# A change to a kernel

A Trainium2 kernel in raw Bass. Each change is traced through the code before it is run; then its result is given, and at the end why.

## The inputs

From the reference program:

~~~python
D_MODEL = 1024
BATCH = 1
SEQ = 512
DEPTH = 1
CHUNK = 64
EPS = 1e-6
NEG_INF = -1e30
CONV_CH = 512
CONV_K = 31
N_Q_HEADS = 8
N_KV_HEADS = 2
HEAD_DIM = 64
Q_GROUP = N_Q_HEADS // N_KV_HEADS
ATTN_WIDTH = N_Q_HEADS * HEAD_DIM
KV_WIDTH = N_KV_HEADS * HEAD_DIM
WINDOW = 128
WINDOW_CHUNKS = WINDOW // CHUNK
BAND = WINDOW_CHUNKS * CHUNK
N_BRANCH = 2
OFF_CONV = 0
OFF_Q = OFF_CONV + 2 * CONV_CH
OFF_K = OFF_Q + ATTN_WIDTH
OFF_V = OFF_K + KV_WIDTH
OFF_GATE = OFF_V + KV_WIDTH
IN_COLS = OFF_GATE + N_BRANCH * D_MODEL
PEER_HEADS = 8
PEER_NKEYS = 128
PEER_N = PEER_NKEYS * PEER_NKEYS
PEER_QDIM = 256
PEER_HALF = PEER_QDIM // 2
PEER_TOPK = 16
PEER_BLOCK = 128
N_MOD = 6
kernel_name = "hybrid_conv_swa_peer_block"
_drawn_inputs = setup_inputs
def setup_inputs(seed: int = 0) -> dict:
    key = jax.random.key(seed)
    ks = jax.random.split(key, 24)
    f32 = jnp.float32
    nrm = lambda k, shape, sc: jax.random.normal(k, shape, f32) * sc
    return {
        "x": nrm(ks[0], (BATCH, SEQ, D_MODEL), 1.0),
        "c": nrm(ks[1], (BATCH, D_MODEL), 1.0),
        "w_ada": nrm(ks[2], (DEPTH, D_MODEL, N_MOD * D_MODEL), D_MODEL ** -0.5),
        "b_ada": nrm(ks[3], (DEPTH, N_MOD * D_MODEL), 0.02),
        "g_norm1": 1.0 + nrm(ks[4], (DEPTH, D_MODEL), 0.02),
        "w_in": nrm(ks[5], (DEPTH, D_MODEL, IN_COLS), D_MODEL ** -0.5),
        "w_dw": nrm(ks[6], (DEPTH, CONV_K, CONV_CH), CONV_K ** -0.5),
        "b_dw": nrm(ks[7], (DEPTH, CONV_CH), 0.02),
        "ln_g": 1.0 + nrm(ks[8], (DEPTH, CONV_CH), 0.02),
        "ln_b": nrm(ks[9], (DEPTH, CONV_CH), 0.02),
        "w_conv_out": nrm(ks[10], (DEPTH, CONV_CH, D_MODEL), CONV_CH ** -0.5),
        "w_attn_out": nrm(ks[11], (DEPTH, ATTN_WIDTH, D_MODEL), ATTN_WIDTH ** -0.5),
        "attn_sinks": nrm(ks[12], (DEPTH, N_Q_HEADS), 0.5),
        "w_out": nrm(ks[13], (DEPTH, D_MODEL, D_MODEL), D_MODEL ** -0.5),
        "g_norm2": 1.0 + nrm(ks[14], (DEPTH, D_MODEL), 0.02),
        "w_pq": nrm(ks[15], (DEPTH, D_MODEL, PEER_HEADS * PEER_QDIM), D_MODEL ** -0.5),
        "sub_keys": nrm(ks[16], (DEPTH, PEER_HEADS, 2, PEER_NKEYS, PEER_HALF), PEER_HALF ** -0.5),
        "peer_u": nrm(ks[17], (DEPTH, PEER_N, D_MODEL), D_MODEL ** -0.5),
        "peer_v": nrm(ks[18], (DEPTH, PEER_N, D_MODEL), PEER_TOPK ** -0.5),
        "g_final": 1.0 + nrm(ks[19], (D_MODEL,), 0.02),
    }
def setup_inputs(seed=0):
    import zlib
    import numpy as np
    out = dict(_drawn_inputs(seed))
    spreads = {}
    factors = {'b_ada': 2.745,
     'g_norm1': 5.462,
     'b_dw': 6.081,
     'ln_g': 27.589,
     'ln_b': 27.118,
     'attn_sinks': 8.0,
     'g_norm2': 16.569,
     'g_final': 7.839}
    for name, (base, spread) in spreads.items():
        noise = np.random.default_rng([zlib.crc32(name.encode()), seed]).standard_normal(out[name].shape)
        drawn = base * np.exp(spread * noise) if base else spread * noise
        out[name] = jnp.asarray(drawn.astype(out[name].dtype))
    for name, factor in factors.items():
        out[name] = (out[name] * factor).astype(out[name].dtype)
    return out
~~~

## The kernel

This version passes the check below. Parts that the changes do not touch are left out, as marked.

~~~python
import math
import numpy as np
import concourse.bass as bass
from concourse import mybir
from contextlib import ExitStack
P = 128
D = 1024
T = 512
KT = D // P
TB = T // P
CT = 4
TAPS = 31
TAPS_BEFORE = 11
HEADS = 8
HD = 64
PAIRS = HEADS // 2
KEYS = 256
PH = 8
NK = 128
TOPK = 16
SLOTS = PH * TOPK
ROWBUF = 8
EPS = 1e-6
DB = TB - 1
DT = DB * P
XT = NK
HT = 32
PIECES = DT // HT
PRING = 3
EARLY = XT // 8
BODY = 16
LATE = BODY - BODY // 8
TURNS = XT // BODY
R_CONV, R_GATE, R_PROJ, R_WOUT, R_PQ, ROUNDS = 0, 1, 3, 4, 5, 7
MODS = 6
CAND = 65
N_RMS1 = 0
N_CONV = 1
N_QKV = N_CONV + 2 * CT
N_LN = N_QKV + 6
N_PROJ = N_LN + 2
N_WOUT = N_PROJ + 2 * KT - 4
N_RMS2 = N_WOUT + KT
N_PQ = N_RMS2 + 1
N_LIST = N_PQ + 2 * PH
BANKS = 4
def build(nc, stream, wada, wqkv, skT, xT, cols, rows, biasd, identd, puT, pu, pv, gmat, hsave, out):
    f32, f32r, i32, u32 = mybir.dt.float32, mybir.dt.float32r, mybir.dt.int32, mybir.dt.uint32
    ALU, ACT, AX = mybir.AluOpType, mybir.ActivationFunctionType, mybir.AxisListType
    NEG = -3.0e38
    with ExitStack() as ctx:
        def sb(name, shape, dt=f32):
            return ctx.enter_context(nc.sbuf_tensor(name, shape, dt))
        def sem(name):
            return ctx.enter_context(nc.semaphore(name))
        big = sb("big", [P, 4 * D * 4])
        wring = big[:, 0:8 * D].rearrange("p (s j k c) -> p s j k c", s=4, j=2, k=KT)
        hT = big[:, 8 * D:12 * D].rearrange("p (k t) -> p k t", k=KT)
        nT = big[:, 12 * D:16 * D].rearrange("p (k t) -> p k t", k=KT)
        mid = sb("mid", [P, 6 * D])
        qkvw = mid[:, :].rearrange("p (j k c) -> p j k c", j=6, k=KT)
        low = sb("low", [P, 4 * D])
        skw = low[:, 0:2 * D].rearrange("p (h n) -> p h n", n=NK)
        bias = low[:, 2 * D:4 * D].rearrange("p (h k) -> p h k", k=KEYS)
        aring = low[:, :].rearrange("p (s c) -> p s c", s=4)
        colv = sb("colv", [P, 208])
        rowv = sb("rowv", [P, HEADS + D])
        ident = sb("ident", [P, P])
        ones = sb("ones", [P, P])
        eps = sb("eps", [P, 1])
        cond = sb("cond", [P, KT])
        mod = sb("mod", [P, 6 * KT])
        coef = sb("coef", [P, 2, KT])
        stats = sb("stats", [P, 2 * T])
        std, rstd = stats[:, 0:T], stats[:, T:2 * T]
        nsink = sb("nsink", [P, HEADS])
        attnT = sb("attnT", [P, PAIRS, T])
        att = sb("att", [P, 8 * T])
        vtok = att[:, 5 * T:6 * T].rearrange("p (b d) -> p b d", b=TB)
        sq = att[:, 6 * T:8 * T].rearrange("p (a t) -> p a t", a=2)
        ssb = att[:, 0:2 * T].rearrange("p (r e k) -> p r e k", r=2, e=2)
        pexp = att[:, 2 * T:4 * T].rearrange("p (r e k) -> p r e k", r=2, e=2)
        ptsb = sb("ptsb", [P, 2, 4, P])
        nmx = sb("nmx", [P, 2, 2])
        mx = sb("mx", [P, 2, 2])
        rs = sb("rs", [P, 2, 2])
        es = sb("es", [P, 2, 2])
        den = sb("den", [P, 2, 2])
        rden = sb("rden", [P, 2, 2])
        dot1 = sb("dot1", [P, ROWBUF])
        dots = sb("dots", [P, SLOTS])
        act_w = sb("act_w", [P, SLOTS])
        islot = sb("islot", [P, ROWBUF], i32)
        eidx = sb("eidx", [P, SLOTS], i32)
        gsum = sb("gsum", [P, TB * PH])
# ... lines 96 to 101 left out
        gates = front.enter_context(nc.sbuf_tensor("gates", [P, 2 * KT, T], f32))
        PADT = T + TAPS - 1
        WORK = CT * PADT + CT * T + 2 * T + PAIRS * T + T
        W = front.enter_context(nc.sbuf_tensor("work", [P, WORK], f32))
# ... lines 106 to 120 left out
        b_ada, g1, g2 = colv[:, 0:48], colv[:, 48:56], colv[:, 56:64]
        b_dw, ln_g, ln_b = colv[:, 64:68], colv[:, 68:72], colv[:, 72:76]
        w_dw = colv[:, 76:76 + CT * TAPS].rearrange("p (m k) -> p m k", m=CT)
        ccol = colv[:, 200:208]
        gfin = rowv[:, HEADS:HEADS + D]
        Q = mid[:, :]
        qh = Q[:, 0:4 * T].rearrange("p (e s t) -> p e s t", e=2, s=2)
        sc = Q[:, 4 * T:4 * T + 2 * 8 * NK].rearrange("p (e r n) -> p e r n", e=2, r=8)
        o1 = 4 * T + 2 * 8 * NK
        sc2 = Q[:, o1:o1 + 8 * NK].rearrange("p (r n) -> p r n", r=8)
        o1 += 8 * NK
        cand, cand2 = (Q[:, o1 + e * 512:o1 + e * 512 + TB * CAND].rearrange("p (b n) -> p b n", b=TB) for e in range(2))
        hot = low[:, 2 * D:4 * D].rearrange("p (s b k a) -> p s b k a", s=2, b=TB, k=TOPK)
        A4 = attnT[:, :, :].rearrange("p m (b h k) -> p m b h k", h=PH, k=TOPK)
        bests, gw, isel, jsel = (A4[:, q] for q in range(4))
        eight = lambda o: att[:, o:o + TB * 2 * TOPK]
        vals, vidx = (eight(o).rearrange("p (b s k) -> p b s k", b=TB, s=2) for o in (0, 128))
        vidf = [eight(o).rearrange("p (b s k) -> p b s k", b=TB, s=2) for o in (256, 384)]
        posa = eight(512).rearrange("p (s b k) -> p s b k", b=TB, s=2).bitcast(u32)
        best, pos, seg, low4, sh, mask, c15 = (
            att[:, 768 + q * 64:768 + (q + 1) * 64].rearrange("p (b k) -> p b k", b=TB) for q in range(7))
        vidx, pos, seg, low4, sh, mask, c15 = (a.bitcast(u32) for a in (vidx, pos, seg, low4, sh, mask, c15))
        diag = sq[:, :, :].rearrange("p a (q c) -> p (a q) c", c=P)
        h_tok = mid[:, 0:4 * D].rearrange("p (b d) -> p b d", b=TB)
        n_tok = ptsb[:, :, :, :].rearrange("p a b c -> p (a b c)")
# ... lines 146 to 159 left out
        ps = ctx.enter_context(nc.psum_tensor("ps", [P, 8, 512], f32))
        PT_B, O_B = ps[:, 6, :], ps[:, 7, :]
        MOD = ps[:, 7, 0:MODS * KT]
# ... lines 163 to 168 left out
        w_here = [sem(f"w_here{s}") for s in range(4)]
        pair_begun = sem("pair_begun")
# ... lines 171 to 174 left out
        tile_done = sem("tile_done")
# ... lines 176 to 178 left out
        sq_ready, sq_used = sem("sq_ready"), sem("sq_used")
        scaled = sem("scaled")
        n_ready = sem("n_ready")
        gate_done, gate_taken = sem("gate_done"), sem("gate_taken")
        gates_ready = sem("gates_ready")
        s_done, s_biased = sem("s_done"), sem("s_biased")
        nmx_ready, exp_done, p_ready = sem("nmx_ready"), sem("exp_done"), sem("p_ready")
        pt_done, pt_ready = sem("pt_done"), sem("pt_ready")
        o_done, o_ready = sem("o_done"), sem("o_ready")
        dve_step = sem("dve_step")
        dve_turn = sem("dve_turn")
        y_ready, yc_ready, yn_ready, silu_ready = sem("y_ready"), sem("yc_ready"), sem("yn_ready"), sem("silu_ready")
        merged = sem("merged")
        attn_projected, attn_merged = sem("attn_projected"), sem("attn_merged")
        sc_done, sc_ready, sc_free = sem("sc_done"), sem("sc_ready"), sem("sc_free")
        pos_ready, sel_free = sem("pos_ready"), sem("sel_free")
        pool_step = sem("pool_step")
        sm_in, sm_exp = sem("sm_in"), sem("sm_exp")
        list_in = sem("list_in")
        xhi_ready, xlo_ready = sem("xhi_ready"), sem("xlo_ready")
        diff_ready, squared, ohj_ready = sem("diff_ready"), sem("squared"), sem("ohj_ready")
        oh_ready, oh_used, g_taken = sem("oh_ready"), sem("oh_used"), sem("g_taken")
        piece_out = [sem(f"piece_out{k}") for k in range(PRING)]
        side_done, side_free = sem("side_done"), sem("side_free")
        h_saved, h_here = [sem(f"h_saved{e}") for e in range(2)], sem("h_here")
# ... lines 204 to 213 left out
        y_sum, y_sq, y_std, y_out = sem("y_sum"), sem("y_sq"), sem("y_std"), sem("y_out")
        def freed(eng, n):
            eng.wait_ge(bank_free[n % BANKS], n // BANKS + 1)
        block = ctx.enter_context(nc.Block())
        @block.sync
        def _(sp):
            sp.dma_start(colv[:, :], cols).then_inc(small_here, 16)
            def load_round(r, wait):
                for s in range(4):
                    if wait:
                        sp.wait_ge(pair_begun, r * 4 + s - 2)
                    sp.dma_start(wring[:, s, :, :, :].rearrange("p a b c -> p (a b c)"),
                                 stream[bass.ds(r * 4 + s, 1), :, :].rearrange("a p f -> (a p) f")
                                 ).then_inc(w_here[s], 16)
            def load_ada(g, wait):
                for e in range(4):
                    if wait:
                        sp.wait_ge(ada_used, g * 4 + e - 3)
                    sp.dma_start(aring[:, e, :], wada[bass.ds(g * 4 + e, 1), :, :].rearrange("a p f -> (a p) f")
                                 ).then_inc(ada_here[e], 16)
            load_ada(0, False)
            sp.dma_start(hT, xT).then_inc(x_here, 16)
            with sp.Fori(1, 2 * KT // 4) as g:
                load_ada(g, True)
# ... lines 238 to 243 left out
            sp.wait_ge(ada_used, MODS * KT)
            sp.dma_start(bias, biasd).then_inc(late_here, 16)
            sp.dma_start(skw, skT).then_inc(late_here, 16)
            with sp.Fori(1, ROUNDS) as r:
                load_round(r, True)
            sp.wait_ge(tile_done, N_LIST)
            def load_u(n, e):
                sp.dma_start(uraw[:, e, :], puT[bass.ds(n, 1), :, :].rearrange("a p f -> (a p) f")
                             ).then_inc(u_here[e], 16)
            for n in range(2):
                load_u(n, n)
            def piece_to_dram(r, k):
                sp.wait_ge(g_taken, r * 24 + 8 * (k + 1) + 4)
                sp.dma_start(gmat[bass.ds(r * PRING + k, 1), :, :].rearrange("a p f -> (a p) f"),
                             piece[:, k, :, :].rearrange("p i t -> p (i t)")).then_inc(piece_out[k], 16)
# ... lines 259 to 264 left out
            def load_v(g, e):
                sp.wait_ge(vlo_ready, g * BODY + 2 * e + 2)
                sp.dma_start(vraw[:, e % 2, :, :],
                             pv[bass.ds((g * BODY + 2 * e) * P, 2 * P), :].rearrange("(a p) f -> p a f", p=P)
                             ).then_inc(v_here[e % 2], 16)
            def load_g(g, q):
                sp.wait_ge(a_ready, g * BODY + 4 * q + 4)
                sp.dma_start(graw[:, q % 2, :, :, :].rearrange("p h a t -> p h (a t)"),
                             gmat[:, :, bass.ds((g * BODY + 4 * q) * HT, 4 * HT)].rearrange("h p f -> p h f")
                             ).then_inc(g_here[q % 2], 16)
            def load_turn(g, last=False):
                i = 0
                for e in range(BODY // 2):
                    if e % 2 == 0:
                        load_g(g, e // 2)
                    load_v(g, e)
                    for _ in range(1 if e % 4 == 3 else 2):
                        if not (last and i >= LATE - 2):
                            sp.wait_ge(ulo_ready, g * LATE + i + 1)
                            load_u(g * LATE + (EARLY + 2 + i), i % 2)
                        i += 1
# ... lines 286 to 300 left out
        def _(pool):
# ... lines 302 to 312 left out
            STEPS = 9
# ... lines 314 to 317 left out
                    def pstep(ins):
                        n[0] += 1
                        ins.then_inc(pool_step, 1)
                        pool.wait_ge(pool_step, h2 * (2 * STEPS) + n[0])
                        nc.gpsimd.sem_inc(pool_turn, 1)
# ... lines 323 to 339 left out
            def rest_early(n, e):
                pool.wait_ge(uhi_ready, n + 1)
                nc.gpsimd.sem_inc(pool_turn, 1)
                nc.gpsimd.tensor_tensor(Us[:, e, 1, :], uraw[:, e, :], Us[:, e, 0, :].bitcast(f32), ALU.subtract
                                        ).then_inc(ulo_early, 1)
            def difference(it, i):
                pool.wait_ge(oh_used, it * 24 + i + 1)
                nc.gpsimd.sem_inc(pool_turn, 1)
                nc.gpsimd.tensor_tensor(ohj_side[:, i // 4 % 3], iotan[:, :].unsqueeze(1).broadcast_to([P, 4, NK]),
                                        lists[:, 1, bass.ds(it * 96 + 4 * i, 4)].unsqueeze(2).broadcast_to([P, 4, NK]),
                                        ALU.subtract).then_inc(diff_ready, 1)
# ... lines 351 to 359 left out
            def fetch(table, k0, r0, wait):
                for s in range(ROWBUF):
                    if wait:
                        pool.wait_ge(row_used, k0 + (r0 - ROWBUF + s + 1))
                    nc.gpsimd.tensor_copy(islot[:, s:s + 1], eidx[:, bass.ds(k0 + s, 1)]).then_inc(slot_copied, 1)
                    pool.wait_ge(slot_copied, k0 + (r0 + s + 1))
                    nc.gpsimd.sem_inc(pool_turn, 1)
                    nc.gpsimd.indirect_dma_start(
                        out=row[:, s, :], out_offset=None, in_=table,
                        in_offset=bass.IndirectOffsetOnAxis(ap=islot[:, s:s + 1], axis=0)).then_inc(row_here[s], 16)
# ... lines 370 to 378 left out
        def _(pe):
            def bank(n):
                if n >= BANKS:
                    pe.wait_ge(bank_free[n % BANKS], n // BANKS)
                return ps[:, n % BANKS, :]
            def column_sums(n, sq0, count):
                o = bank(n)
                for k in range(count):
                    pe.wait_ge(sq_ready, sq0 + k + 1)
                    mm = nc.tensor.matmul(o, ones[:, :], sq[:, (sq0 + k) % 2, :], start=(k == 0), stop=(k == count - 1))
                    mm.then_inc(sq_used if k < count - 1 else tile_done, 1)
            def modulation(q):
                pe.wait_ge(macc_ready, q + 1)
                for c in range(KT):
                    mm = nc.tensor.matmul((MOD if q < 2 else MOD2)[:, q * KT + c:q * KT + c + 1], macc[:, q, c * P:(c + 1) * P], ones[:, 0:1],
                                          start=True, stop=True)
                return mm
            def product(o, lhs, rhs, count=KT, begins=False, need=None):
                for k in range(count):
                    if need is not None:
                        pe.wait_ge(n_ready, need + k + 1)
                    mm = nc.tensor.matmul(o, lhs(k), rhs(k), start=(k == 0), stop=(k == count - 1))
                    if begins and k == 0:
                        mm.then_inc(pair_begun, 1)
                return mm
            pe.wait_ge(consts, 1)
# ... lines 405 to 407 left out
            for s in range(4):
                pe.wait_ge(w_here[s], (R_CONV + 1) * 16)
                for j in range(2):
                    mm = product(bank(N_CONV + 2 * s + j), lambda k: wring[:, s, j, k, :], lambda k: nT[:, k, :], begins=j == 0,
                                 need=0 if s == 0 and j == 0 else None)
                    mm.then_inc(tile_done, 1)
            pe.wait_ge(qkvw_here, 16)
            for j in range(5):
                mm = product(bank(N_QKV + j), lambda k: qkvw[:, j, k, :], lambda k: nT[:, k, :])
                mm.then_inc(tile_done, 1)
            o = bank(N_QKV + 5)
            for b in range(TB):
                mm = product(o[:, b * P:(b + 1) * P], lambda k: nT[:, k, b * P:(b + 1) * P], lambda k: qkvw[:, 5, k, :])
            mm.then_inc(tile_done, 1)
            pe.wait_ge(mod_ready, 1)
            for j in range(2, 6):
# ... lines 424 to 439 left out
            def gate_tile(a):
                s, j = a % 8 // 2, a % 2
                if j == 0:
                    pe.wait_ge(w_here[s], (a // 8 + R_GATE + 1) * 16)
                if a >= 2:
                    pe.wait_ge(gate_taken, a - 1)
                mm = product(ps[:, 4 + a % 2, :], lambda k: wring[:, s, j, k, :], lambda k: nT[:, k, :], begins=j == 0)
                mm.then_inc(gate_done, 1)
# ... lines 448 to 479 left out
            o = bank(N_LN)
            pe.wait_ge(y_ready, CT)
            mm = product(o, lambda k: ones[:, :], lambda k: y[:, k, :], CT)
            mm.then_inc(tile_done, 1)
            def attn_projection(d):
                if d == 0:
                    pe.wait_ge(gate_taken, 2 * KT)
                    pe.wait_ge(o_ready, TB)
                if d % 2 == 0:
                    pe.wait_ge(w_here[d // 2], (R_PROJ + 1) * 16)
                mm = product(ps[:, 4 + d, :], lambda k: wring[:, d // 2, d % 2, CT + k, :], lambda k: attnT[:, k, :], CT)
                mm.then_inc(attn_projected, 1)
            attn_projection(0)
            column_sums(N_LN + 1, KT, CT)
            for d in range(1, 4):
                attn_projection(d)
            pe.wait_ge(silu_ready, CT)
            for s in range(4):
                if s >= 2:
                    pe.wait_ge(w_here[s], (R_PROJ + 1) * 16)
                for j in range(2):
                    d = 2 * s + j
                    n = N_PROJ + (d if d < 4 else 2 * d - 4)
                    mm = product(bank(n), lambda k: wring[:, s, j, k, :], lambda k: y[:, k, :], CT, begins=j == 0)
                    mm.then_inc(tile_done, 1)
                    if d >= 4:
                        mm = product(bank(n + 1), lambda k: wring[:, s, j, CT + k, :], lambda k: attnT[:, k, :], CT)
                        mm.then_inc(tile_done, 1)
            pe.wait_ge(merged, KT)
            for s in range(4):
                pe.wait_ge(w_here[s], (R_WOUT + 1) * 16)
                for j in range(2):
                    mm = product(bank(N_WOUT + 2 * s + j), lambda k: wring[:, s, j, k, :], lambda k: gates[:, k, :],
                                 begins=j == 0)
                    mm.then_inc(tile_done, 1)
            column_sums(N_RMS2, KT + CT, KT)
            def transposed(i, src, b, half):
                pe.wait_ge(side_free, i - 1)
                for q in range(4):
                    mm = nc.tensor.transpose(ps[:, 6 + i % 2, q * P:(q + 1) * P],
                                             src[:, 4 * half + q, b * P:(b + 1) * P], ident[:, :])
                mm.then_inc(side_done, 1)
            for r in range(2):
                for s in range(4):
                    pe.wait_ge(w_here[s], (r + R_PQ + 1) * 16)
                    for j in range(2):
                        n0 = N_PQ + 2 * s + j
                        pe.wait_ge(bank_free[n0 % BANKS], r * 2 + n0 // BANKS)
                        mm = product(ps[:, n0 % BANKS, :], lambda k: wring[:, s, j, k, :], lambda k: nT[:, k, :],
                                     begins=j == 0, need=KT if r == s == j == 0 else None)
                        mm.then_inc(tile_done, 1)
                    if r == s == 0:
                        pe.wait_ge(mod_ready, 4)
# ... lines 533 to 553 left out
            for q, src in enumerate((isel, jsel, gw)):
                o = bank(N_LIST + q)
                for b in range(DB):
                    mm = nc.tensor.transpose(o[:, b * P:(b + 1) * P],
                                             src[:, b + 1, :, :].rearrange("p h k -> p (h k)"), ident[:, :])
                mm.then_inc(tile_done, 1)
            for q in range(3):
                freed(pe, N_LIST + q)
            pe.wait_ge(side_free, 2 * TB + 4)
            nc.tensor.sem_inc(oh_used, 12)
            def hidden(n, e, early=False):
                if early:
                    pe.wait_ge(ulo_early, n + 1)
                else:
                    pe.wait_ge(ulo_ready, n - (EARLY - 1))
                pe.wait_ge(gel_ready, n + 1)
                for k in range(KT):
                    hi, lo = (Us[:, e, w, k * P:(k + 1) * P] for w in range(2))
                    for a, b in ((hi, 0), (hi, 1), (lo, 0)):
                        mm = nc.tensor.matmul(ps[:, 6 + e, 0:DT], a, xs[:, b, k, :],
                                              start=(k == 0 and a is hi and b == 0), stop=(k == KT - 1 and a is lo))
                mm.then_inc(u_done, 1)
# ... lines 576 to 590 left out
            def output(o, e, last=False):
                pe.wait_ge(alo_ready, o + (1 + 3))
                pe.wait_ge(vlo_ready, o + (1 + 4))
                for b in range(DB):
                    hi, lo = (As[:, e, w, b * P:(b + 1) * P] for w in range(2))
                    for a, w in ((hi, 0), (hi, 1), (lo, 0)):
                        for half in range(2):
                            mm = nc.tensor.matmul(ps[:, 2 * b + half, :], a, Vs[:, e, w, half * T:(half + 1) * T],
                                                  start=False, stop=(last and a is lo))
                    if last or b == DB - 1:
                        mm.then_inc(v_done, 1)
            def dense_turn(g, last=False):
                for d in range(BODY):
                    nxt = d + 1
                    if nxt % 8 != 7 and not (last and nxt == BODY):
                        i = nxt - nxt // 8
                        hidden(g * LATE + (EARLY + i), i % 2)
                    output(g * BODY + d, d % 2, last and d == BODY - 1)
# ... lines 609 to 617 left out
        def _(act):
            f = nc.scalar.activation
            act.wait_ge(small_here, 16)
            f(cond[:, :], ccol, ACT.Silu).then_inc(cond_ready, 1)
            def squares(src, n0, used, count, need):
                for k in range(count):
                    need(k)
                    if k >= 2:
                        act.wait_ge(sq_used, used + k - 1)
                    f(sq[:, (n0 + k) % 2, :], src(k), ACT.Square).then_inc(sq_ready, 1)
            def root(n, count):
                act.wait_ge(tile_done, n + 1)
                f(std, ps[:, n % BANKS, :], ACT.Sqrt, bias=eps[:, 0:1], scale=1.0 / count
                  ).then_inc(bank_free[n % BANKS], 1)
            def modulate(stage, shift0):
                for k in range(KT):
                    act.wait_ge(scaled, stage * KT + k + 1)
                    f(nT[:, k, :], nT[:, k, :], ACT.Identity, scale=coef[:, stage, k:k + 1],
                      bias=mod[:, shift0 + k:shift0 + k + 1]).then_inc(n_ready, 1)
            act.wait_ge(x_here, 16)
            squares(lambda k: hT[:, k, :], 0, 0, KT, lambda k: None)
# ... lines 639 to 642 left out
            for m in range(CT):
                n = N_CONV + 2 * m + 1
                act.wait_ge(tile_done, n + 1)
                if m >= 2:
                    freed(act, n - 5)
                f(sg[:, m % 2, :], ps[:, n % BANKS, :], ACT.Sigmoid).then_inc(bank_free[n % BANKS], 1)
            for j in range(6):
                n = N_QKV + j
                act.wait_ge(tile_done, n + 1)
                dst = (qT[:, j, :] if j < 4 else kT[:, :] if j == 4 else
                       vtok[:, :, :].rearrange("p b d -> p (b d)"))
                f(dst, ps[:, n % BANKS, :], ACT.Copy, scale=HD ** -0.5 if j < 4 else 1.0
                  ).then_inc(bank_free[n % BANKS], 1)
            def att_evac(a):
                b = a // PAIRS
                act.wait_ge(pt_done, a + 1)
                s0 = P if b == 0 else 0
                view = lambda t: t.rearrange("p (e k) -> p e k", e=2)[:, :, s0:KEYS]
                f(view(ptsb[:, a % 2, :, :].rearrange("p c q -> p (c q)")), view(PT_B), ACT.Copy).then_inc(pt_ready, 1)
                if a % PAIRS == PAIRS - 1:
                    act.wait_ge(o_done, b + 1)
                    f(attnT[:, :, b * P:(b + 1) * P], O_B.rearrange("p (m q) -> p m q", m=PAIRS), ACT.Copy
                      ).then_inc(o_ready, 1)
            def gate_evac(a):
                act.wait_ge(gate_done, a + 1)
                f(gates[:, a, :], ps[:, 4 + a % 2, :], ACT.Copy).then_inc(gate_taken, 1)
            for a in range(TB * PAIRS):
                c0 = P if a < PAIRS else 0
# ... lines 671 to 678 left out
                    att_evac(a - 1)
                    gate_evac(a - 1)
            att_evac(TB * PAIRS - 1)
            gate_evac(TB * PAIRS - 1)
            squares(lambda k: y[:, k, :], KT, KT - 1, CT, lambda k: act.wait_ge(yc_ready, k + 1))
            root(N_LN + 1, CT * P)
            for m in range(CT):
                act.wait_ge(yn_ready, m + 1)
                f(y[:, m, :], y[:, m, :], ACT.Silu, scale=ln_g[:, m:m + 1], bias=ln_b[:, m:m + 1]).then_inc(silu_ready, 1)
            act.wait_ge(gate_taken, TB * PAIRS)
            for j in (0, 2, 1, 3):
                f(gates[:, 4 * j:4 * j + 4, :], gates[:, 4 * j:4 * j + 4, :], ACT.Sigmoid).then_inc(gates_ready, 1)
            squares(lambda k: hT[:, k, :], KT + CT, KT + CT - 2, KT, lambda k: freed(act, N_WOUT + k))
            root(N_RMS2, D)
            act.wait_ge(mod_ready, 3)
            modulate(1, 3 * KT)
            for k in range(KT):
                act.wait_ge(n_ready, KT + k + 1)
                f(xs[:, 0, k, :], nT[:, k, P:T], ACT.Copy).then_inc(xhi_ready, 1)
            for half in range(2):
                act.wait_ge(side_done, half + 1)
                f(g2row[:, half * T:(half + 1) * T], ps[:, 6 + half, :], ACT.Copy).then_inc(side_free, 1)
            nc.scalar.sem_inc(sc_ready, 1)
            nc.scalar.sem_inc(sc_free, 2)
            for e in range(2):
                nc.scalar.sem_inc(h_saved[e], 16)
            with act.Fori(0, PH // 2) as h2:
                h = h2 * 2
                for e in range(2):
                    for half in range(2):
                        n0 = N_PQ + 2 * e + half
                        act.wait_ge(tile_done, h * 2 + n0 + 1)
                        f(qh[:, e, half, :], ps[:, n0 % BANKS, :], ACT.Copy).then_inc(bank_free[n0 % BANKS], 1)
                    act.wait_ge(sc_done, h + e + 1)
                    act.wait_ge(sc_free, h + e + 1)
# ... lines 714 to 717 left out
                    act.wait_ge(h_saved[e], h2 * 16 + 16)
                    f(n_tok[:, e * T:(e + 1) * T], ps[:, 6 + e, :], ACT.Copy).then_inc(side_free, 1)
                    act.wait_ge(side_free, h + e + 3)
                    act.dma_start(hsave[:, bass.ds((h + e) * T, T)], n_tok[:, e * T:(e + 1) * T]).then_inc(h_saved[e], 16)
            for half in range(2):
                act.wait_ge(side_done, 3 + 2 * TB + half)
                act.wait_ge(h_saved[half], 16 * (TB + 1))
                f(n_tok[:, half * T:(half + 1) * T], ps[:, 6 + half, :], ACT.Copy).then_inc(side_free, 1)
            act.wait_ge(sm_in, 1)
            f(gw[:, :, :, :], gw[:, :, :, :], ACT.Exp).then_inc(sm_exp, 1)
            for q in range(3):
                n = N_LIST + q
                act.wait_ge(tile_done, n + 1)
                f(lists[:, q, :], ps[:, n % BANKS, 0:DT], ACT.Copy).then_inc(bank_free[n % BANKS], 1)
            def round_u(n, e, g):
                act.wait_ge(u_here[e], g * 16 + 16)
                act.wait_ge(u_done, n + 1)
                f(Us[:, e, 0, :], uraw[:, e, :], ACT.Copy).then_inc(uhi_ready, 1)
            act.wait_ge(xlo_ready, KT)
            nc.scalar.sem_inc(u_done, 2)
# ... lines 738 to 742 left out
            with act.Fori(0, PIECES // PRING) as it:
                for i in range(24):
                    c, k = i % 4, i // 8
                    if c == 0:
# ... lines 747 to 749 left out
                        act.wait_ge(squared, it * 6 + i // 4 + 1)
                        f(x, x, ACT.Relu, scale=-1.0, bias=ones[:, 0:1]).then_inc(ohj_ready, 1)
                    if i % 6 == 1:
                        j = i // 6
# ... lines 754 to 757 left out
                    f(piece[:, k, :, i % 8 * 4:i % 8 * 4 + 4].rearrange("p i t -> p t i"),
                      ps[:, c, :].rearrange("p (t i) -> p t i", t=4), ACT.Copy).then_inc(g_taken, 1)
                    if i % 6 == 2:
                        j = i // 6
# ... lines 762 to 769 left out
            def dense_turn(g, last=False):
                for d in range(BODY):
# ... lines 772 to 783 left out
                    act.wait_ge(v_done, o + 1)
                    f(Vs[:, d % 2, 0, :], vraw[:, d // 2 % 2, d % 2, :], ACT.Copy).then_inc(vhi_ready, 1)
            with act.Fori(0, TURNS // 2) as g:
                dense_turn(g)
# ... lines 788 to 792 left out
            for b in range(TB):
                act.wait_ge(y_sum, b + 1)
                f(row[:, 0, :], yout[:, b, :], ACT.Square, accum_out=ssum[:, b:b + 1]).then_inc(y_sq, 1)
                act.wait_ge(y_sq, b + 1)
                f(sstd[:, b:b + 1], ssum[:, b:b + 1], ACT.Sqrt, bias=eps[:, 0:1], scale=1.0 / D).then_inc(y_std, 1)
        @block.vector
        def _(dve):
            v = nc.vector
            count = [0]
            def step(ins):
                count[0] += 1
                ins.then_inc(dve_step, 1)
            def settled():
                dve.wait_ge(dve_step, count[0])
            def scale_rows(stage, between=None):
                n = N_RMS2 if stage else N_RMS1
                freed(dve, n)
                step(v.reciprocal(rstd, std))
                settled()
                for k in range(KT):
                    if stage and k == 0:
                        dve.wait_ge(gate_done, 2 * KT)
                    v.tensor_tensor(nT[:, k, :], hT[:, k, :], rstd, ALU.mult).then_inc(scaled, 1)
                    if between and k == 3:
                        between()
            def take_mod(done, c0, c1):
                dve.wait_ge(mod_done, done)
                return v.tensor_tensor(mod[:, c0:c1], (MOD if done == 1 else MOD2)[:, c0:c1], b_ada[:, c0:c1], ALU.add)
# ... lines 821 to 836 left out
            def first_coefficients():
                step(take_mod(1, 0, 2 * KT))
                settled()
                v.scalar_tensor_tensor(coef[:, 0, :], mod[:, KT:2 * KT], 1.0, g1, ALU.add, ALU.mult
                                       ).then_inc(mod_ready, 1)
# ... lines 842 to 846 left out
            for m in range(CT):
                modulation(m + 2)
                n = N_CONV + 2 * m
                dve.wait_ge(tile_done, n + 1)
                freed(dve, n + 1)
                v.tensor_tensor(u[:, m, TAPS - 1:PADT], ps[:, n % BANKS, :], sg[:, m % 2, :], ALU.mult
# ... lines 853 to 856 left out
            def att_norm(a):
                c0 = P if a < PAIRS else 0
                dve.wait_ge(exp_done, a + 1)
                step(v.tensor_tensor(den[:, a % 2, :], rs[:, a % 2, :], es[:, a % 2, :], ALU.add))
                settled()
                step(v.reciprocal(rden[:, a % 2, :], den[:, a % 2, :]))
                settled()
                for e in range(2):
                    i = v.tensor_scalar(pexp[:, a % 2, e, c0:KEYS], pexp[:, a % 2, e, c0:KEYS],
                                        rden[:, a % 2, e:e + 1], None, ALU.mult)
                i.then_inc(p_ready, 1)
# ... lines 868 to 884 left out
            for a in range(TB * PAIRS):
                m = a % PAIRS
                c0 = P if a < PAIRS else 0
                S = ps[:, 2 * (a % 2):2 * (a % 2) + 2, :]
# ... lines 889 to 911 left out
            att_norm(TB * PAIRS - 1)
            dve.wait_ge(y_ready, CT)
            dve.wait_ge(tile_done, N_LN + 1)
            v.tensor_scalar(rstd, ps[:, N_LN % BANKS, :], 1.0 / (CT * P), None, ALU.mult
                            ).then_inc(bank_free[N_LN % BANKS], 1)
            freed(dve, N_LN)
            for m in range(CT):
                v.tensor_tensor(y[:, m, :], y[:, m, :], rstd, ALU.subtract).then_inc(yc_ready, 1)
            freed(dve, N_LN + 1)
            step(v.reciprocal(rstd, std))
            settled()
            dve.wait_ge(yc_ready, CT)
            for m in range(CT):
                v.tensor_tensor(y[:, m, :], y[:, m, :], rstd, ALU.mult).then_inc(yn_ready, 1)
            for d in range(KT):
                n = N_PROJ + (d if d < 4 else 2 * d - 4)
                if d % 4 == 0:
                    dve.wait_ge(gates_ready, 2 * (d // 4) + 2)
                if d < 4:
                    dve.wait_ge(attn_projected, d + 1)
                dve.wait_ge(tile_done, n + (1 if d < 4 else 2))
                v.tensor_tensor(gates[:, d, :], ps[:, n % BANKS, :], gates[:, d, :], ALU.mult
                                ).then_inc(bank_free[n % BANKS], 1)
                if d < 4:
                    v.tensor_tensor(gates[:, KT + d, :], ps[:, 4 + d, :], gates[:, KT + d, :], ALU.mult
                                    ).then_inc(attn_merged, 1)
                    dve.wait_ge(attn_merged, d + 1)
                else:
                    v.tensor_tensor(gates[:, KT + d, :], ps[:, (n + 1) % BANKS, :], gates[:, KT + d, :], ALU.mult
                                    ).then_inc(bank_free[(n + 1) % BANKS], 1)
                    freed(dve, n + 1)
                freed(dve, n)
                v.tensor_tensor(gates[:, d, :], gates[:, d, :], gates[:, KT + d, :], ALU.add).then_inc(merged, 1)
            dve.wait_ge(mod_ready, 2)
            for d in range(KT):
                n = N_WOUT + d
                dve.wait_ge(tile_done, n + 1)
                v.scalar_tensor_tensor(hT[:, d, :], ps[:, n % BANKS, :], mod[:, 2 * KT + d:2 * KT + d + 1], hT[:, d, :],
                                       ALU.mult, ALU.add).then_inc(bank_free[n % BANKS], 1)
            for k in range(4, KT):
                freed(dve, N_WOUT + k)
            scale_rows(1)
            for k in range(KT):
                i = v.tensor_scalar(diag[:, k, :], ident[:, :], mod[:, 5 * KT + k:5 * KT + k + 1], None, ALU.mult)
            i.then_inc(mod_ready, 1)
            step(v.memset(c15, 15))
            base = count[0]
            per = [0]
            def hstep(ins, h):
                per[0] += 1
                ins.then_inc(dve_step, 1)
            def hsettled(h, e, k):
                dve.wait_ge(dve_step, h * k + base + per[0])
                v.sem_inc(dve_turn, 1)
            STEPS = 72
            def one_hot(h):
                dve.wait_ge(sel_free, h + 1)
                for half in range(2):
                    i = v.tensor_tensor(hot[:, half].rearrange("p b k a -> p (b k) a"),
                                        posa[:, half].rearrange("p b k -> p (b k)").unsqueeze(2)
                                        .broadcast_to([P, TB * TOPK, TOPK]),
                                        iotan[:, 1 - half:1 - half + TOPK].unsqueeze(1)
                                        .broadcast_to([P, TB * TOPK, TOPK]), ALU.is_equal)
                i.then_inc(pos_ready, 1)
# ... lines 976 to 1079 left out
            def rest_u(n, e):
                dve.wait_ge(uhi_ready, n + 1)
                v.tensor_tensor(Us[:, e, 1, :], uraw[:, e, :], Us[:, e, 0, :].bitcast(f32), ALU.subtract
                                ).then_inc(ulo_ready, 1)
# ... lines 1084 to 1104 left out
            def dot(g, s):
                dve.wait_ge(row_here[s], (g + 1) * 16)
                v.tensor_tensor_reduce(out=row[:, s, :], in0=row[:, s, :], in1=n_tok, scale=1.0, scalar=0.0,
                                       op0=ALU.mult, op1=ALU.add, accum_out=dot1[:, s:s + 1]).then_inc(row_used, 1)
            def dots_out(g):
                dve.wait_ge(row_used, g * ROWBUF + ROWBUF)
                v.tensor_copy(dots[:, bass.ds(g * ROWBUF, ROWBUF)], dot1[:, :]).then_inc(dots_ready, 1)
                dve.wait_ge(dots_ready, g + 1)
            def add_row(g, s):
                dve.wait_ge(row_here[s], (g + 1) * 16)
                dve.wait_ge(row_used, g * ROWBUF + (s - 1))
                v.scalar_tensor_tensor(acc[:, s % 2, :], row[:, s, :],
                                       act_w[:, bass.ds(g * ROWBUF + (s - SLOTS), 1)],
                                       acc[:, s % 2, :], ALU.mult, ALU.add).then_inc(row_used, 1)
            def dense_turn(g, rows, last=False):
                for d in range(BODY):
                    nxt = d + 1
                    if nxt % 8 != 7 and not (last and nxt == BODY):
                        i = nxt - nxt // 8
                        rest_u(g * LATE + (EARLY + i), i % 2)
                    weigh(g, d)
                    for s in (2 * (d % 4), 2 * (d % 4) + 1):
                        rows(g * 4 + d // 4, s)
                    if rows is dot and d % 4 == 3:
                        dots_out(g * 4 + d // 4)
# ... lines 1130 to 1143 left out
            def residual(b):
                if b >= 1:
                    dve.wait_ge(v_done, XT + 1 + b)
                src = acc[:, 0, :] if b == 0 else ps[:, 2 * b - 2:2 * b, :].rearrange("p h d -> p (h d)")
                step(v.tensor_tensor(yout[:, b, :], src, g2row, ALU.mult))
                settled()
                v.tensor_tensor(yout[:, b, :], yout[:, b, :], h_tok[:, b, :], ALU.add).then_inc(y_sum, 1)
            def norm(b):
                dve.wait_ge(y_std, b + 1)
                step(v.reciprocal(srstd[:, b:b + 1], sstd[:, b:b + 1]))
                settled()
                v.scalar_tensor_tensor(yout[:, b, :], yout[:, b, :], srstd[:, b:b + 1], gfin, ALU.mult, ALU.mult
                                       ).then_inc(y_out, 1)
# ... lines 1157 to 1163 left out
def slope_bias():
    slopes = (2.0 ** (-8.0 * np.arange(1, HEADS + 1) / HEADS)).astype(np.float32)
    q = np.arange(P)[:, None] + P
    k = np.arange(KEYS)[None, :]
    chunk = k // HD - q // HD
    seen = (chunk == 0) | (chunk == -1)
    dist = np.abs(q - k).astype(np.float32)
    order = [m + PAIRS * e for m in range(PAIRS) for e in range(2)]
    return np.stack([np.where(seen, -slopes[h] * dist, np.float32(-1e30)) for h in order], 1).astype(np.float32)
def tiles(w):
    n = w.shape[1] // P
    return w.reshape(-1, P, n, P).transpose(2, 1, 0, 3).reshape(n, P, -1)
def kernel(x, c, w_ada, b_ada, g_norm1, w_in, w_dw, b_dw, ln_g, ln_b, w_conv_out, w_attn_out, attn_sinks, w_out,
# ... lines 1177 to 1180 left out
    A = np.asarray
# ... lines 1182 to 1206 left out
    aps = [nc.dram_tensor(k, a.shape, _mybir.dt.from_np(a.dtype), kind="ExternalInput").ap() for k, a in arrays.items()]
    out = nc.dram_tensor("out", (T, D), _mybir.dt.float32, kind="ExternalOutput").ap()
    gmat = nc.dram_tensor("gmat", (PIECES, P, NK * HT), _mybir.dt.float32, kind="Internal").ap()
    hsave = nc.dram_tensor("hsave", (P, TB * D), _mybir.dt.float32, kind="Internal").ap()
# ... lines 1211 to 1214 left out
~~~

## The check

Each version is built for the chip and then run in the instruction-level simulator with its race detector on. The run must end, and the outputs must be finite and agree with the reference within bounds. A version can fail by a data race, a semaphore race, a deadlock, NaN or inf, wrong values, a read of memory that it has not written, or a refusal by the build. The simulator fills memory that was never written with NaN and refuses most reads of bytes that still belong to an earlier tile.

## Change 1, to the kernel above

~~~diff
--- before.py
+++ after.py
@@ -57,11 +57,14 @@
         wring = big[:, 0:8 * D].rearrange("p (s j k c) -> p s j k c", s=4, j=2, k=KT)
         hT = big[:, 8 * D:12 * D].rearrange("p (k t) -> p k t", k=KT)
         nT = big[:, 12 * D:16 * D].rearrange("p (k t) -> p k t", k=KT)
+        place = ExitStack()
+        mparts = place.enter_context(nc.sbuf_tensor("mparts", [P, 2, KT, T], f32r))
+        place.close()
         mid = sb("mid", [P, 6 * D])
         qkvw = mid[:, :].rearrange("p (j k c) -> p j k c", j=6, k=KT)
         low = sb("low", [P, 4 * D])
-        skw = low[:, 0:2 * D].rearrange("p (h n) -> p h n", n=NK)
-        bias = low[:, 2 * D:4 * D].rearrange("p (h k) -> p h k", k=KEYS)
+        skw = low[:, 2 * D:4 * D].rearrange("p (h n) -> p h n", n=NK)
+        bias = low[:, 0:2 * D].rearrange("p (h k) -> p h k", k=KEYS)
         aring = low[:, :].rearrange("p (s c) -> p s c", s=4)
         colv = sb("colv", [P, 208])
         rowv = sb("rowv", [P, HEADS + D])
@@ -75,12 +78,15 @@
         std, rstd = stats[:, 0:T], stats[:, T:2 * T]
         nsink = sb("nsink", [P, HEADS])
         attnT = sb("attnT", [P, PAIRS, T])
+        place = ExitStack()
+        wparts = place.enter_context(nc.sbuf_tensor("wparts", [P, 2, 2, D], f32r))
+        place.close()
+        ptsb = sb("ptsb", [P, 2, 4, P])
         att = sb("att", [P, 8 * T])
         vtok = att[:, 5 * T:6 * T].rearrange("p (b d) -> p b d", b=TB)
         sq = att[:, 6 * T:8 * T].rearrange("p (a t) -> p a t", a=2)
         ssb = att[:, 0:2 * T].rearrange("p (r e k) -> p r e k", r=2, e=2)
         pexp = att[:, 2 * T:4 * T].rearrange("p (r e k) -> p r e k", r=2, e=2)
-        ptsb = sb("ptsb", [P, 2, 4, P])
         nmx = sb("nmx", [P, 2, 2])
         mx = sb("mx", [P, 2, 2])
         rs = sb("rs", [P, 2, 2])
@@ -130,7 +136,7 @@
         sc2 = Q[:, o1:o1 + 8 * NK].rearrange("p (r n) -> p r n", r=8)
         o1 += 8 * NK
         cand, cand2 = (Q[:, o1 + e * 512:o1 + e * 512 + TB * CAND].rearrange("p (b n) -> p b n", b=TB) for e in range(2))
-        hot = low[:, 2 * D:4 * D].rearrange("p (s b k a) -> p s b k a", s=2, b=TB, k=TOPK)
+        hot = low[:, 0:2 * D].rearrange("p (s b k a) -> p s b k a", s=2, b=TB, k=TOPK)
         A4 = attnT[:, :, :].rearrange("p m (b h k) -> p m b h k", h=PH, k=TOPK)
         bests, gw, isel, jsel = (A4[:, q] for q in range(4))
         eight = lambda o: att[:, o:o + TB * 2 * TOPK]
@@ -188,6 +194,8 @@
         dve_step = sem("dve_step")
         dve_turn = sem("dve_turn")
         y_ready, yc_ready, yn_ready, silu_ready = sem("y_ready"), sem("yc_ready"), sem("yn_ready"), sem("silu_ready")
+        wout_hi, wout_lo = sem("wout_hi"), sem("wout_lo")
+        merged_hi, merged_lo = sem("merged_hi"), sem("merged_lo")
         merged = sem("merged")
         attn_projected, attn_merged = sem("attn_projected"), sem("attn_merged")
         sc_done, sc_ready, sc_free = sem("sc_done"), sem("sc_ready"), sem("sc_free")
@@ -505,13 +513,19 @@
                     if d >= 4:
                         mm = product(bank(n + 1), lambda k: wring[:, s, j, CT + k, :], lambda k: attnT[:, k, :], CT)
                         mm.then_inc(tile_done, 1)
-            pe.wait_ge(merged, KT)
-            for s in range(4):
-                pe.wait_ge(w_here[s], (R_WOUT + 1) * 16)
-                for j in range(2):
-                    mm = product(bank(N_WOUT + 2 * s + j), lambda k: wring[:, s, j, k, :], lambda k: gates[:, k, :],
-                                 begins=j == 0)
-                    mm.then_inc(tile_done, 1)
+            for d in range(KT):
+                pe.wait_ge(wout_lo, d + 1)
+                o = bank(N_WOUT + d)
+                for k in range(KT):
+                    if d == 0:
+                        pe.wait_ge(merged_lo, k + 1)
+                    hi, lo = (wparts[:, d % 2, w, k * P:(k + 1) * P] for w in range(2))
+                    for a, b in ((hi, 0), (hi, 1), (lo, 0)):
+                        mm = nc.tensor.matmul(o, a, mparts[:, b, k, :], start=(k == 0 and a is hi and b == 0),
+                                              stop=(k == KT - 1 and a is lo))
+                        if d % 2 == 0 and k == 0 and a is hi and b == 0:
+                            mm.then_inc(pair_begun, 1)
+                mm.then_inc(tile_done, 1)
             column_sums(N_RMS2, KT + CT, KT)
             def transposed(i, src, b, half):
                 pe.wait_ge(side_free, i - 1)
@@ -688,6 +702,19 @@
             act.wait_ge(gate_taken, TB * PAIRS)
             for j in (0, 2, 1, 3):
                 f(gates[:, 4 * j:4 * j + 4, :], gates[:, 4 * j:4 * j + 4, :], ACT.Sigmoid).then_inc(gates_ready, 1)
+            def wout_round(d):
+                act.wait_ge(w_here[d // 2], (R_WOUT + 1) * 16)
+                if d >= 2:
+                    act.wait_ge(tile_done, N_WOUT + d - 1)
+                f(wparts[:, d % 2, 0, :], wring[:, d // 2, d % 2, :, :].rearrange("p k c -> p (k c)"), ACT.Copy
+                  ).then_inc(wout_hi, 1)
+            wout_round(0)
+            wout_round(1)
+            for k in range(KT):
+                act.wait_ge(merged, k + 1)
+                f(mparts[:, 0, k, :], gates[:, k, :], ACT.Copy).then_inc(merged_hi, 1)
+            for d in range(2, KT):
+                wout_round(d)
             squares(lambda k: hT[:, k, :], KT + CT, KT + CT - 2, KT, lambda k: freed(act, N_WOUT + k))
             root(N_RMS2, D)
             act.wait_ge(mod_ready, 3)
@@ -923,6 +950,14 @@
             dve.wait_ge(yc_ready, CT)
             for m in range(CT):
                 v.tensor_tensor(y[:, m, :], y[:, m, :], rstd, ALU.mult).then_inc(yn_ready, 1)
+            def merged_rest(d):
+                dve.wait_ge(merged_hi, d + 1)
+                v.tensor_tensor(mparts[:, 1, d, :], gates[:, d, :], mparts[:, 0, d, :].bitcast(f32), ALU.subtract
+                                ).then_inc(merged_lo, 1)
+            def wout_rest(d):
+                dve.wait_ge(wout_hi, d + 1)
+                v.tensor_tensor(wparts[:, d % 2, 1, :], wring[:, d // 2, d % 2, :, :].rearrange("p k c -> p (k c)"),
+                                wparts[:, d % 2, 0, :].bitcast(f32), ALU.subtract).then_inc(wout_lo, 1)
             for d in range(KT):
                 n = N_PROJ + (d if d < 4 else 2 * d - 4)
                 if d % 4 == 0:
@@ -942,12 +977,20 @@
                     freed(dve, n + 1)
                 freed(dve, n)
                 v.tensor_tensor(gates[:, d, :], gates[:, d, :], gates[:, KT + d, :], ALU.add).then_inc(merged, 1)
+                if d >= 1:
+                    merged_rest(d - 1)
+                if d == 5:
+                    wout_rest(0)
+                    wout_rest(1)
+            merged_rest(KT - 1)
             dve.wait_ge(mod_ready, 2)
             for d in range(KT):
                 n = N_WOUT + d
                 dve.wait_ge(tile_done, n + 1)
                 v.scalar_tensor_tensor(hT[:, d, :], ps[:, n % BANKS, :], mod[:, 2 * KT + d:2 * KT + d + 1], hT[:, d, :],
                                        ALU.mult, ALU.add).then_inc(bank_free[n % BANKS], 1)
+                if d + 2 < KT:
+                    wout_rest(d + 2)
             for k in range(4, KT):
                 freed(dve, N_WOUT + k)
             scale_rows(1)
~~~

### Trace

1. Hunks in order.
- Layout a: `mparts` [P,2,KT,T] f32r is placed and released before `mid` and `low`. `skw` moves to `low[:, 2D:4D]` and `bias` to `low[:, 0:2D]`.
- Layout b: `wparts` [P,2,2,D] f32r is placed and released before `ptsb`, which now precedes `att`.
- `hot` moves to `low[:, 0:2D]`.
- Four semaphores are new: `wout_hi`, `wout_lo`, `merged_hi`, `merged_lo`.
- PE: the w_out product becomes three matmuls per k on split operands. Its waits on `merged` and on `w_here` for R_WOUT go.
- ACT: `wout_round(d)` and the copies into `mparts[:, 0]` are added before the squares of `hT`.
- DVE: `merged_rest` and `wout_rest` are defined, then called in the merge loop and in the residual loop.

2. Which bytes does `mparts` cover? It takes 2·8·512 = 8192 words. `mid` has 6144, so 2048 remain, which is `low[:, 0:2D]`. Half 0 is mid words 0..4095; half 1 is mid 4096..6143 plus all of `bias`. `skw` starts at low word 2048, just past the end, so it survives until the PQ rounds. `hot` needs 2·4·16·16 = 2048 words and fits where `bias` was.

3. Which bytes does `wparts` cover? It takes 4096 words: `ptsb` has 1024, then `att` 0..3071, which is 6T. That covers `ssb`, `pexp`, words 4T..5T and `vtok`. `sq` starts at 6T and is free of it, which matters because `sq` is used soon after. Peak space at either placement is small, as each is released before neighbours that together are larger take the same bytes.

4. Old users of `wparts` bytes. ACT first writes them in `wout_round(0)`. Before that, `att_evac(15)` waits `pt_done` 16 (PE has read `pexp`, and DVE's normalisation came before through `p_ready`) and `o_done` 4. The latter comes after PE's reads of `ptsb` and `vtok`. ACT's exponentials read `ssb` on ACT's own queue, strict FIFO per the Trainium skill's TensorE page, so `wout_hi` 1 covers them for DVE, which overwrites `ssb` in `wout_rest(0)`. The att_scores lines are partly left out, but `exp_done` 16 precedes the last transpose. DVE first writes the low half in `wout_rest(0)` after `wout_hi`, so it inherits the same order.

5. Old users of `mparts` bytes. `qkvw` is read by PE up to tile 14. ACT waited for those tiles in its QKV evacuation, and DVE waits `tile_done` N_LN+1 = 16. `bias` is consumed in the score loop, whose reading lines are left out. The scores of all 16 pairs precede `exp_done` 16, which DVE awaits in `att_norm(15)`. `aring` ended at `ada_used` 48, which gates the DMA of `bias` itself. Nothing printed reaches these bytes unordered.

6. Merge loop counts. d=0: DVE increments `merged` to 1; ACT waits `merged` 1, copies gates 0 and sets `merged_hi` 1. d=1: DVE merges 1, then `merged_rest(0)` waits `merged_hi` 1. d=5: `merged_rest(4)`, then `wout_rest(0)` and `(1)` wait `wout_hi` 1 and 2. After the loop `merged_rest(7)` waits 8. DVE's reread of gates d follows its own write through `merged` and `merged_hi`, so no same-engine visibility gap remains.

7. Can DVE at d=1 stall for ever? It needs `merged_hi` 1, so ACT must be past `wout_round(0)` and `(1)`, which need `w_here[0]` at 80. The sync queue issues that load at `pair_begun` ≥ 4·4+0−2 = 14. PROJ begins count 13 at d=0 and 14 at d=2. Does PE reach d=2 without DVE's merges? N_PROJ = 17, so d=2 is tile 19 in bank 3, waiting `bank_free[3]` 4, which is tile 15, freed before the loop. Tiles 17 and 18 need tiles 13 and 14. `silu_ready` 4 comes from ACT before these copies. So 14 is met, and no cycle forms. `gates_ready` is also issued earlier on ACT.

8. Remaining loads of round 4: s=1 needs 15 (PROJ d=4), s=2 needs 16 (d=6), s=3 needs 17 (WOUT d=0). PE's d=4 uses tiles 21 and 22, whose banks 1 and 2 are freed by DVE's d=0 and 1; DVE can advance by step 7. WOUT d=0 needs `wout_lo` 1 and `merged_lo` 1..8, and neither needs slot 3.

9. W_OUT pipeline. N_WOUT = 29. ACT `wout_round(2)` waits `tile_done` 30, so tile 29 (d=0) has finished with parity 0. DVE in the residual loop at d=0 waits 30, writes `hT`, then `wout_rest(2)` waits `wout_hi` 3. PE d=2 waits `wout_lo` 3. Middle: `wout_round(5)` waits 33, meaning d=3 done; DVE calls `wout_rest(5)` at d=3 after `tile_done` 33. Last: `wout_round(7)` waits 35 (d=5), and DVE at d=5 does `wout_rest(7)` giving 8. Each dependency points to a smaller d. ACT has no squares to perform for DVE or PE meanwhile, and `bank_free` for tiles 29..32 comes from DVE alone, so PE d=4 (tile 33) proceeds.

10. Overwriting `wparts`. The high half of parity 0 is read by PE d=0 and by DVE `wout_rest(0)`. The latter precedes `wout_lo` 1, then PE, then tile 29, so `tile_done` 30 covers both. The low half has only PE as reader, covered by DVE's own wait.

11. Is the weight ring overwritten too early, now that ACT and DVE read it? Round 5 slot s waits `pair_begun` 18+s. WOUT pair q raises it to 17+q at its first matmul, so slot s waits for d = 2s+2. That matmul follows PE's wait `wout_lo` ≥ 2s+3, hence DVE finished 2s and 2s+1, and ACT before it. Slot 3 waits 21, the first PQ pair, which follows `wout_lo` 8. The increment condition `d % 2 == 0 and k == 0 and a is hi and b == 0` holds four times, keeping 20 after the round.

12. Removed PE waits. `merged` ≥ 8 is implied by `merged_lo` 8. `w_here[s]` at 80 is seen by ACT; PE next waits 96, and the round 5 DMA is ordered after the 80 by step 11, so the increments cannot mix.

13. Legality and values. The matmuls read f32r on both sides, written as f32r by ACT Copy and DVE subtract, with N=512 in one bank. `start` is true only at the first of 24, `stop` at k=7 with `lo`. One group is open per bank, matching the Trainium skill's PSUM page on `first_mm`. hi·hi + hi·lo + lo·hi drops only the lo·lo term. The weight flatten "p k c -> p (k c)" agrees with `k * P:(k + 1) * P`. DVE's two SBUF inputs start at partition 0. `mm.then_inc(pair_begun)` and `tile_done` fall on different matmuls.

14. Afterwards. ACT's squares wait `freed(N_WOUT + k)`; `sq` is untouched. PQ writes to `Q`, `vals`, `hot` and `n_tok` follow `tile_done` past 37, so all `mparts` and `wparts` reads are over. Late tensors over `gates` are placed in left-out lines; the new gate reads by ACT and DVE end before tile 36 through `merged_lo`. Left-out select, two_heads and alias lines cannot be checked against the `hot`/`skw` swap.

15. Weighing. No printed line yields a race, cycle or bad value. The riskiest new access is ACT and DVE reading `wring` while sync reloads it, closed by `pe.wait_ge(wout_lo, d + 1)` ahead of the `pair_begun` increment. Next is the overlay of `ptsb` and `att`, closed by `act.wait_ge(o_done, b + 1)`. The forecast is a pass, with residual doubt in the hidden alias lines.

Verdict before the run: it passes the check (chance of passing: 86 in 100).

### Result

The version passed the check.

## Why change 1 passed

A near version deadlocked:

~~~text
DeadlockException: Deadlock detected!
simulate(): machine quiescent with 22 timeline(s) still parked — deadlock:
  core 0 I-2052: parked on SemWait { wait: SyncWait { sync_type: semaphore, id: 148, ant_name: Some("wout_lo"), wait_mode: sem_ge_imm, wait_value: Some(6), wait_reg: None }, receive_overhead_ns: 12 }
  core 0 I-4555: parked on SemWait { wait: SyncWait { sync_type: semaphore, id: 126, ant_name: Some("sq_used"), wait_mode: sem_ge_imm, wait_value: Some(11), wait_reg: None }, receive_overhead_ns: 8 }
[cut]
~~~

From that version to this one:

~~~diff
--- before.py
+++ after.py
@@ -714,9 +714,7 @@
                 act.wait_ge(merged, k + 1)
                 f(mparts[:, 0, k, :], gates[:, k, :], ACT.Copy).then_inc(merged_hi, 1)
-            def wout_tile_taken(k):
-                if k + 2 < KT:
-                    wout_round(k + 2)
-                freed(act, N_WOUT + k)
-            squares(lambda k: hT[:, k, :], KT + CT, KT + CT - 2, KT, wout_tile_taken)
+            for d in range(2, KT):
+                wout_round(d)
+            squares(lambda k: hT[:, k, :], KT + CT, KT + CT - 2, KT, lambda k: freed(act, N_WOUT + k))
             root(N_RMS2, D)
             act.wait_ge(mod_ready, 3)
~~~

The place most easily broken is ACT's issue order. PE needs `wout_lo` d+1 for each W_OUT tile, DVE's `wout_rest(d)` needs `wout_hi` d+1, and ACT gives that only in `wout_round(d)`. The passing code finishes `for d in range(2, KT): wout_round(d)` before `squares(...)`. `wout_round(d)` waits only for round 4's weights and `tile_done` N_WOUT+d-1, so it always depends on an earlier tile.

The near version called `wout_round(k + 2)` inside `squares`. At k=2 it issued `wout_round(4)`, then reached `act.wait_ge(sq_used, used + k - 1)`, with used = KT+CT-2 = 10, so 11. The earlier column sums give 7+3 = 10. The eleventh increment comes from `column_sums(N_RMS2, ...)`, which PE issues after all eight W_OUT tiles. `wout_round(5)` stood behind that wait, at k=3. PE at d=5 therefore waited `wout_lo` 6 for ever.

The message shows both values: I-2052 parked on `wout_lo` 6 and I-4555 on `sq_used` 11. That I-2052 is PE's and I-4555 is ACT's is likely; the message names no engine.

The deciding rule comes from the code and the message: on an in-order queue, a wait must not precede the work that its own increment depends on.

The trace in hindsight. The forecast was right. Step 9 decided it: `wout_round(2)` waits 30, `wout_round(5)` waits 33, `wout_round(7)` waits 35, and "ACT has no squares to perform for DVE or PE meanwhile" names the ordering that the near version lacked. Step 15 ranked the `wring` reload as riskiest and did not name this one. The pass settles, for the simulated schedule, the doubts of steps 5 and 14 over the left-out score, select, two_heads and alias lines; on a chip they are not run.

To carry over. When producer work is added to an engine's queue beside a helper with its own waits, check that no such wait, here `sq_used` 11, needs a later engine phase that itself waits for producer work still queued behind it.
